# A change to a kernel

A Trainium2 kernel in Tile. Each change is traced through the code before it is run; then its result is given, and at the end why.

## The inputs

From the reference program:

~~~python
D_MODEL = 1024
BATCH = 1
SEQ = 256
DEPTH = 2
N_MIXERS = 2
EPS = 1e-6
NEG_INF = -1e30
FORCE_SCORE = 1e9
N_HEADS = 16
HEAD_DIM = 64
N_KV_GROUPS = 4
HEADS_PER_GROUP = N_HEADS // N_KV_GROUPS
ATTN_WIDTH = N_HEADS * HEAD_DIM
KV_WIDTH = N_KV_GROUPS * HEAD_DIM
CMP_BLOCK = 32
CMP_STRIDE = 16
CMP_HIDDEN = 256
SEL_BLOCK = 64
SEL_TOPK = 16
WINDOW = 512
Q_BLOCK = 64
NSA_IN = ATTN_WIDTH + 6 * KV_WIDTH + 3 * N_HEADS + ATTN_WIDTH
SSM_WIDTH = D_MODEL
SSM_GROUP = 16
SSM_GROUPS = SSM_WIDTH // SSM_GROUP
SSM_STATE = 64
SCAN_CHUNK = 128
DT_MIN = 1e-3
DT_MAX = 1e-1
kernel_name = "nsa_s5_interleaved_hybrid"
_drawn_inputs = setup_inputs
def setup_inputs(seed: int = 0) -> dict:
    key = jax.random.key(seed)
    kx, k0, k1, k2, k3, kf = jax.random.split(key, 6)
    inputs = {'x': jax.random.normal(kx, (BATCH, SEQ, D_MODEL), jnp.float32)}
    inputs.update(_nsa_params(k0, 'l0_'))
    inputs.update(_s5_params(k1, 'l1_'))
    inputs.update(_nsa_params(k2, 'l2_'))
    inputs.update(_s5_params(k3, 'l3_'))
    inputs['final_norm'] = 1.0 + _normal(kf, (D_MODEL,), 0.02)
    return inputs
def setup_inputs(seed=0):
    import zlib
    import numpy as np
    out = dict(_drawn_inputs(seed))
    spreads = {}
    factors = {'l0_norm': 7.493,
     'l0_cmp_k_pe': 8.0,
     'l0_cmp_v_pe': 43.676,
     'l1_norm': 29.292,
     'l1_log_dt': 31.216,
     'l1_lambda_re': 64.0,
     'l1_lambda_im': 30.536,
     'l1_b_re': 43.296,
     'l1_b_im': 43.048,
     'l1_c_re': 43.824,
     'l1_c_im': 43.752,
     'final_norm': 7.304}
    for name, (base, spread) in spreads.items():
        noise = np.random.default_rng([zlib.crc32(name.encode()), seed]).standard_normal(out[name].shape)
        drawn = base * np.exp(spread * noise) if base else spread * noise
        out[name] = __import__('jax').numpy.asarray(drawn.astype(out[name].dtype))
    for name, factor in factors.items():
        out[name] = (out[name] * factor).astype(out[name].dtype)
    return out
~~~

## The kernel

This version passes the check below. Parts that the changes do not touch are left out, as marked.

~~~python
import math
from contextlib import ExitStack
import concourse.bass as bass
import concourse.tile as tile
from concourse import mybir
from concourse._compat import with_exitstack
F32 = mybir.dt.float32
F32R = mybir.dt.float32r
I32 = mybir.dt.int32
AF = mybir.ActivationFunctionType
ALU = mybir.AluOpType
AX = mybir.AxisListType
PSUM = bass.MemoryType.PSUM
P = 128
S = 256
D = 1024
KT = D // P
EPS = 1e-6
NQ, NK = 2, 2
G0 = 4
R0 = 4
NB = 16
L = 8
NCH = S // L
GS = 64
# ... lines 26 to 33 stand in the diff
WCOL = {"ck": 1024, "cv": 1280, "k0": 1536, "v0": 1792, "k1": 2048, "v1": 2304}
PRE = "k0 k1 v0 v1 gt ck cv q0"
FILL = "q1 q1 m q1 q1 m q1 q1 m q1 q1 m m m m m c z0 q2 z1 q3 z2 z3"
RATES = (4, 3)
SLOT_L = [4 * lh + l4 for l4 in range(4) for lh in range(2)]
def _slope(h):
    return 2.0 ** (-8.0 * (h + 1) / 16.0)
@with_exitstack
def kernel_body(
# ... lines 43 to 46 left out
    w_in0: bass.AP,
# ... lines 48 to 69 left out
):
    nc = tc.nc
    V, A, PL, T = nc.vector, nc.scalar, nc.gpsimd, nc.tensor
    def dump(name, ap):
        if dbg is not None and name in dbg:
            nc.sync.dma_start(dbg[name], ap)
    const = ctx.enter_context(tc.tile_pool(name="const", bufs=1))
    wp = ctx.enter_context(tc.tile_pool(name="wp", bufs=2))
    actp = ctx.enter_context(tc.tile_pool(name="actp", bufs=4))
# ... lines 79 to 81 left out
    def ps_phase(name, bufs):
        if "cm" in phase:
            phase["cm"].__exit__(None, None, None)
        phase["cm"] = tc.tile_pool(name=name, bufs=1, space=PSUM, reuse_waits="tile")
        phase["pool"] = phase["cm"].__enter__()
        phase["bufs"] = bufs
    def bank(tag="b1", bufs=None):
        return phase["pool"].tile([P, 512], F32, tag=tag, name=tag, bufs=bufs or phase["bufs"])
# ... lines 90 to 96 left out
    def raw_tile(shape, name="raw"):
        return wp.tile(shape, F32, tag="raw", name=name, bufs=4)
    xin = actp.tile([P, NQ, D], F32, tag="actT", name="xin")
# ... lines 100 to 103 left out
    ident = const.tile([P, P], F32, name="ident")
    PL.memset(ident, 1.0)
    PL.affine_select(ident, ident, pattern=[[-1, P]], compare_op=ALU.is_equal,
                     fill=0.0, base=0, channel_multiplier=1)
    ones = const.tile([P, P], F32, name="ones")
    PL.memset(ones, 1.0)
    s5 = ctx.enter_context(tc.tile_pool(name="s5", bufs=1))
    ep = s5.tile([P, GS, L, 16], F32, name="ep")
# ... lines 112 to 137 left out
    for t_, v_ in ((sgn, -1.0), (nsg, 1.0)):
        PL.memset(t_[0:64], v_)
        PL.memset(t_[64:128], -v_)
    PL.memset(b1c[:, GS], 0.0)
    tb_, ba, bb = (ep[:, 8 * i:8 * i + 8].rearrange("p g l c -> p (g l) c") for i in range(3))
    cnat = ep[:, 24:32].rearrange("p t l c -> p t (l c)").rearrange("p t (r q) -> p t r q", r=2)
    def s5_loads():
        nc.scalar.dma_start(ba[0:64], b_re.rearrange("g p c -> p g c"))
        nc.scalar.dma_start(ba[64:128], b_im.rearrange("g p c -> p g c"))
        for i, cc in enumerate((c_re, c_im)):
            nc.scalar.dma_start(cnat[:, :, i], cc.rearrange("(t g) c p -> (g c) t p", t=8))
    hooks = []
    def tick():
        for f in hooks:
            f()
    ahead = {}
    lo_eng = [PL, PL, V, V]
    def load_w(w, k0, nk, c0, n):
        raw = raw_tile([P, nk, n])
        nc.sync.dma_start(raw, w[k0 * P:(k0 + nk) * P, c0:c0 + n].rearrange("(k p) c -> p k c", p=P))
        return raw
# ... lines 159 to 177 stand in the diff
    def proj_T_steps(dsts, w, c0, m, xh, xl):
        n = m * len(dsts)
        nk = min(KT, 1024 // n)
        for k0 in range(0, KT, nk):
            wh, wl = stream(w, k0, nk, c0, n)
            tick()
            for i in range(nk):
                k = k0 + i
                for e, dst in enumerate(dsts):
                    a = wh[:, i, e * m:(e + 1) * m]
                    b = wl[:, i, e * m:(e + 1) * m]
                    T.matmul(dst, a, xh[:, k], start=(k == 0 and e == 0), stop=False)
                    T.matmul(dst, a, xl[:, k], start=False, stop=False)
                    T.matmul(dst, b, xh[:, k], start=False, stop=(k == KT - 1 and e == len(dsts) - 1))
                yield
    def proj_T(*a):
        for _ in proj_T_steps(*a):
            pass
    def proj_N_steps(dsts, w, c0, n, xh, xl, one_bank=False):
        nk = 1024 // n
        for k0 in range(0, KT, nk):
            wh, wl = stream(w, k0, nk, c0, n)
            tick()
            for j, dst in enumerate(dsts):
                for i in range(nk):
                    k = k0 + i
                    a = xh[:, k, j * P:(j + 1) * P]
                    b = xl[:, k, j * P:(j + 1) * P]
                    T.matmul(dst, a, wh[:, i], start=(k == 0 and not (one_bank and j > 0)), stop=False)
                    T.matmul(dst, a, wl[:, i], start=False, stop=False)
                    T.matmul(dst, b, wh[:, i], start=False, stop=(k == KT - 1 and not (one_bank and j == 0)))
            yield
# ... lines 210 to 215 stand in the diff
        yield
        yi = smp.tile([P, 1], I32, tag="rs_i", name="rs_i")
        V.tensor_scalar(yi, v.bitcast(I32), -0.5, float(0x5F3759DF), op0=ALU.mult, op1=ALU.add)
        yield
        y, c = yi.bitcast(F32), 1.0
        t = smp.tile([P, 1], F32, tag="rs_t", name="rs_t")
# ... lines 222 to 229 left out
    def rsqrt_mean(ss, part=None):
        out_ = []
        for _ in rsqrt_steps(ss, out_, part):
            pass
        return out_
    def row_bcast(r, c, dst, dg):
        V.tensor_scalar(dg, ident, r, c, op0=ALU.mult, op1=ALU.mult)
        T.matmul(dst, ones, dg, start=True, stop=True)
    g0c = const.tile([P, KT], F32, name="g0c")
    FIRST = [WCOL[n] for n in PRE.split()[:2]]
    for c_ in range(2):
        prefetch(w_in0, 4 * c_, 4, FIRST[0], 256)
    nc.sync.dma_start(ldt, log_dt.unsqueeze(1))
    nc.sync.dma_start(lre, lam_re)
    nc.sync.dma_start(lim, lam_im)
    for c_ in range(2):
        prefetch(w_in0, 4 * c_, 4, FIRST[1], 256)
    xn = actp.tile([P, KT, S], F32, tag="actT", name="xn")
    sqs = xn.rearrange("p (j k) s -> p j (k s)", j=NQ)
# ... lines 249 to 268 stand in the diff
        for r in (rq[1], rq[0]) * 12:
            next(r, None)
        for j in range(NQ):
# ... lines 272 to 288 stand in the diff
    nc.sync.dma_start(rows[24:40], pe_v.rearrange("(k l) d -> k (l d)", l=2))
    nc.sync.dma_start(rows[0:8], n1.rearrange("(k p) -> k p", p=P))
    nc.sync.dma_start(rows[40:48], d_skip.rearrange("(k g) c -> k (g c)", k=8))
    d4 = d_skip.rearrange("(k j u) c -> u k j c", k=8, j=4)
    r4 = rows[48:56].rearrange("k (j u c) -> k u j c", j=4, u=2)
# ... lines 294 to 296 left out
    bbT.insert(0, (0, actp.tile([P, NB0, P], F32, tag="actT", name="bbT0")))
    MAGIC = 12582912.0
    def vts(o, i, s1, s2=None, op0=ALU.mult, op1=None):
        if op1 is None:
# ... lines 301 to 304 left out
        V.tensor_tensor(o, a, b_, op=op)
    def vstt(o, a, s_, b_, op0, op1):
        V.scalar_tensor_tensor(o, a, s_, b_, op0=op0, op1=op1)
    def ptt(o, a, b_, op=ALU.mult):
        PL.tensor_tensor(o, a, b_, op=op)
# ... lines 310 to 315 left out
    def chain_gen():
# ... lines 317 to 322 left out
        vts(kf, kf, MAGIC, op0=ALU.subtract)
# ... lines 324 to 338 left out
        V.reciprocal(den, den)
# ... lines 340 to 399 left out
    def s5_gen():
        for hf in range(2):
            A.activation(bb[64 * hf:64 * hf + 64], ba[64 - 64 * hf:128 - 64 * hf], AF.Copy)
        yield
        pT = prm.tile([P, 7, GS], F32, name="pT")
# ... lines 405 to 426 left out
        for hf in range(2):
            vts(pair[64 * hf:64 * hf + 64],
                pT[64 * hf:64 * hf + 64, 4:7].rearrange("p q (t u i) -> p u q t i", u=2, i=4)[:, hf], 1.0)
        pr, pi = pw[:, 0], pw[:, 1]
        c0 = prm.tile([P, 4, GS], F32, name="c0")
# ... lines 432 to 486 left out
        bp = tc.tile_pool(name="bbp", bufs=1, side="right", reuse_waits="tile")
        sh_ld["bp"] = bp
        bbT.append((NB0 + NB1, bp.__enter__().tile([P, GS - NB0 - NB1, P], F32, name="bbT2")))
        xm = tc.tile_pool(name="xn", bufs=1, side="right", reuse_waits="tile")
# ... lines 491 to 521 left out
        V.tensor_tensor(i16, ident[:, 0:16], ident[:, 16:32], op=ALU.add)
        for q in range(2, 8):
            V.tensor_tensor(i16, i16, ident[:, 16 * q:16 * q + 16], op=ALU.add)
        dkv = dk.rearrange("p (a u) c -> p u a c", u=2)
        for u in range(2):
            V.tensor_tensor(dkv[:, u], i16.unsqueeze(1).to_broadcast([P, 8, 16]),
                            colsT[:, 40 + 8 * u:48 + 8 * u].unsqueeze(2).to_broadcast([P, 8, 16]), op=ALU.mult)
        yield
        for q in range(4):
            kb = bg_bank().rearrange("p (a c) -> p a c", c=P)
            for i4 in range(4):
                for j in range(4):
                    i8 = 4 * q + i4
                    g = 8 * (i8 // 2) + 2 * j + i8 % 2
                    T.matmul(kb[32 * j:32 * j + 32, i4], b1c[:, g:g + 2].rearrange("p g c -> p (g c)"),
                             ep[:, g].rearrange("p l c -> p (l c)"), start=True, stop=True,
                             tile_position=(0, 32 * j))
            ks_ = slice(4 * q, 4 * q + 4)
            A.activation(kt_[:, ks_], kb, AF.Copy)
# ... lines 541 to 550 left out
    att = tc.tile_pool(name="att", bufs=1, reuse_waits="tile")
    atp = att.__enter__()
    dist = atp.tile([P, S], F32, name="dist")
    PL.iota(dist, pattern=[[-1, S]], base=P, channel_multiplier=1, allow_small_or_imprecise_dtypes=True)
    PL.affine_select(dist, dist, pattern=[[-1, S]], compare_op=ALU.is_ge, fill=1e34,
                     base=P, channel_multiplier=1)
    valid = atp.tile([P, 1], F32, name="valid")
    PL.memset(valid, 1.0)
    PL.affine_select(valid, valid, pattern=[[0, 1]], compare_op=ALU.is_ge, fill=0.0,
                     base=-31, channel_multiplier=1)
    cdist = atp.tile([P, NQ, NB], F32, name="cdist")
    PL.iota(cdist, pattern=[[P, NQ], [-16, NB]], base=0, channel_multiplier=1,
            allow_small_or_imprecise_dtypes=True)
    PL.tensor_scalar(cdist, cdist, -15.5, None, op0=ALU.add)
    cbias = atp.tile([P, NQ, 16, NB], F32, name="cbias")
    slopes = atp.tile([P, 16], F32, name="slopes")
    for h in range(16):
        PL.memset(slopes[:, h:h + 1], -_slope(h))
    for j in range(NQ):
        PL.tensor_tensor(cbias[:, j], cdist[:, j].unsqueeze(1).to_broadcast([P, 16, NB]),
                         slopes.unsqueeze(2).to_broadcast([P, 16, NB]), op=ALU.mult)
    for j in range(NQ):
        PL.affine_select(cbias[:, j], cbias[:, j], pattern=[[0, 16], [-16, NB]], compare_op=ALU.is_ge,
                         fill=-1e30, base=j * P - 31, channel_multiplier=1)
    kcT = atp.tile([P, G0, 32], F32, name="kcT")
    PL.memset(kcT, 0.0)
# ... lines 577 to 585 stand in the diff
    pr_cm = tc.tile_pool(name="psr", bufs=1, space=PSUM, side="right", reuse_waits="tile")
    prp = pr_cm.__enter__()
    def su_bank():
        return prp.tile([P, 512], F32, tag="su", name="su", bufs=2)
    x3 = x2.rearrange("(n j l) d -> j l n d", j=2, l=4)
    zcol = 2608
    def fm():
        return bank("b1", 2).rearrange("p (e s) -> p e s", e=2)
    blk = [bbT[0][1][:, 8 * kv:8 * kv + 8].rearrange("p g x -> p (g x)").rearrange("p (l g n) -> p l g n", l=16, g=G0)
           for kv in range(2)]
    w2 = ozf[:, 0:2].rearrange("p k s -> p (k s)").rearrange("p (v t u d) -> p v t u d", v=2, t=2, u=2)
    hidTv4 = ozf[:, 2:4].rearrange("p k s -> p (k s)").rearrange("p (t g r n) -> p t g r n", t=2, g=G0, r=R0)
    hid = ozf[:, 4]
    hidT = ozf[:, 5].rearrange("p (t v x) -> p t v x", t=2, v=2)
    gT = ozf[0:48, 6]
# ... lines 601 to 607 stand in the diff
            for lp in range(2):
                src = bk[64 * gp:64 * gp + 64, e]
                o = blk[kv][64 * lp:64 * lp + 64, :, g, 0:NB - 1]
                win = bass.AP(tensor=src.tensor, offset=src.offset + lp,
                              ap=[src.ap[0], [2, 16], [16, NB - 1]])
                V.tensor_tensor(o, win, pe[64 * lp:64 * lp + 64].unsqueeze(2).to_broadcast([64, 16, NB - 1]),
                                op=ALU.add)
    def mlp_steps():
        hidp = bank("cm", 1)
        for hf in range(4):
            raws = []
            for w1 in (w1_k, w1_v):
                raws.append(raw_tile([P, 4, 256]))
                nc.sync.dma_start(raws[-1], w1.rearrange("(k p) c -> p k c", p=P)[:, hf * 4:hf * 4 + 4])
            if hf == 0:
                for kv, w, dups in ((0, w2_k, 2), (1, w2_v, 1)):
                    for dup in range(dups):
                        nc.sync.dma_start(w2[:, kv, :, dup], w.rearrange("(t p) d -> p t d", p=P))
            for i in range(4):
                lp = hf * 4 + i
                for kv in range(2):
                    T.matmul(hidp[64 * kv:64 * kv + 64, :256], blk[kv][:, lp].rearrange("p g n -> p (g n)"),
                             raws[kv][:, i], start=(lp == 0), stop=(lp == 15))
                if i % 2:
                    yield
        A.activation(hid, hidp[:, :256], AF.Tanh, scale=0.5)
        V.scalar_tensor_tensor(hid, hid, 1.0, hidp[:, :256], op0=ALU.add, op1=ALU.mult)
        dump("hid", hid)
    def cmp_steps():
        b = bank("cm", 1)
        for t in range(2):
            T.transpose(b[:, t * P:(t + 1) * P], hid[:, t * P:(t + 1) * P], ident)
        V.tensor_copy(hidT.rearrange("p t v x -> p (t v x)"), b[:, :256])
        b = bank("cm", 1)
        for t in range(2):
            T.matmul(b[:, :G0 * NB], w2[:, 0, t].rearrange("p u d -> p (u d)"), hidT[:, t, 0],
                     start=(t == 0), stop=(t == 1))
        V.tensor_scalar(kcT[:, :, 0:NB], b[:, :G0 * NB].rearrange("p (g n) -> p g n", n=NB), 0.5, None, op0=ALU.mult)
        dump("kcT", kcT)
        V.tensor_reduce(vm, ident[:R0 * NB, :R0 * NB].rearrange("p (r n) -> p r n", n=NB), axis=AX.X, op=ALU.add)
        V.tensor_scalar(vm, vm, 0.5, None, op0=ALU.mult)
        for t in range(2):
            V.tensor_copy(hidTv4[:, t], hidT[:, t, 1].rearrange("p (g n) -> p g n", n=NB).unsqueeze(2)
                          .to_broadcast([P, G0, R0, NB]))
        yield
        b = bank("cm", 1)
        for g in range(G0):
            for t in range(2):
                T.matmul(b[:R0 * NB, g * 64:g * 64 + 64], hidTv4[:, t, g].rearrange("p r n -> p (r n)"),
                         w2[:, 1, t, 0], start=(t == 0), stop=(t == 1))
        for r in range(R0):
            V.tensor_scalar(vc2[:, :, r], b[:R0 * NB, :256].rearrange("p (g d) -> p g d", g=G0), vm[:, r:r + 1],
                            None, op0=ALU.mult)
        dump("vc2", vc2)
# ... lines 662 to 668 stand in the diff
                A.activation(kh[64 * hf:64 * hf + 64, gp::2, br], src, AF.Copy)
# ... lines 670 to 696 stand in the diff
        for hf in range(2):
            A.activation(qts[hf][hs], bk[64 * hf:64 * hf + 64], AF.Copy)
        for hf in range(2):
            V.tensor_tensor(qts[hf][ls], bk[64 * hf:64 * hf + 64], qts[hf][hs].bitcast(F32), op=ALU.subtract)
# ... lines 701 to 707 stand in the diff
        z_of[g] = z2
    kinds = {"c": c_steps, "k": k_steps, "v": v_steps, "q": q_steps, "z": z_steps}
    gens, done = {}, set()
    def gen_of(name):
        if name == "gt":
# ... lines 713 to 720 left out
    def step(name):
# ... lines 722 to 724 left out
        n_steps[name] = n_steps.get(name, 0) + 1
        next(g, None)
        if n_steps[name] == STEPS.get(name, KT):
# ... lines 728 to 732 left out
    for i, name in enumerate(PRE.split()):
        if i == 1:
            b = bank("cm", 1)
            T.transpose(b[:, :56], rows, ident[:56, :56])
            V.tensor_copy(colsT, b[:, :56])
# ... lines 738 to 745 stand in the diff
    while "params" not in sh_ld:
        adv(1)
    aw = tc.tile_pool(name="aw", bufs=1, reuse_waits="tile")
    awp = aw.__enter__()
    def cmp_branch(g, qs):
        b = bank("cm", 1)
        for r in range(R0):
            T.matmul(b[32 * r:32 * r + 32, :S], kcT[:, g], qs[r % 2][:, r // 2].bitcast(F32), start=True, stop=True,
                     tile_position=(0, 32 * r))
        sct = awp.tile([P, S], F32, tag="sct", name="sct", bufs=1)
        V.tensor_copy(sct, b[:, :S])
        b = bank("cm", 1)
        for j in range(NQ):
            T.transpose(b[:, j * P:(j + 1) * P], sct[:, j * P:(j + 1) * P], ident)
        sc = awp.tile([P, NQ, R0, NB], F32, tag="sc", name="sc", bufs=2)
# ... lines 761 to 763 left out
        V.tensor_reduce(mx, sc, axis=AX.X, op=ALU.max)
        V.tensor_tensor(sc, sc, mx.unsqueeze(3).to_broadcast([P, NQ, R0, NB]), op=ALU.subtract)
        A.activation(sc, sc, AF.Exp)
        sm = smp.tile([P, NQ, R0], F32, tag="sm", name="sm")
        V.tensor_reduce(sm, sc, axis=AX.X, op=ALU.add)
        V.tensor_scalar(sm, sm, 1e-30, None, op0=ALU.max)
        V.reciprocal(sm, sm)
        V.tensor_tensor(sm, sm, gate[:, :, 4 * g:4 * g + 4], op=ALU.mult)
        V.tensor_tensor(sc, sc, sm.unsqueeze(3).to_broadcast([P, NQ, R0, NB]), op=ALU.mult)
        return sc
    def cmp_transpose(sc):
        b = bank("cm", 1)
        for j in range(NQ):
            T.transpose(b[:R0 * NB, j * P:(j + 1) * P], sc[:, j].rearrange("p r n -> p (r n)"), ident)
# ... lines 778 to 870 stand in the diff
        if not oz_hl:
            oz_hl.extend(actp.tile([P, KT, S], F32R, tag="actT", name=n) for n in ("ozh", "ozl"))
        for ht in hts:
            A.activation(oz_hl[0][:, ht], ozf[:, ht], AF.Copy)
            V.tensor_tensor(oz_hl[1][:, ht], ozf[:, ht], oz_hl[0][:, ht].bitcast(F32), op=ALU.subtract)
    fill = FILL.split()
    seq = []
    for name in fill:
        seq += [name] * (1 if fill.count(name) > 1 else STEPS.get(name, KT))
    units = [(g, pr, u) for g in range(G0) for pr in range(2) for u in range(3)]
    owed = 0.0
    pairs, cmps, pcT = {}, {}, {}
    def fill_next():
        if seq:
            step(seq.pop(0))
    def fill_until(key):
        while key not in done:
# ... lines 888 to 894 left out
    def stage_s(n):
        if n < len(units):
            g, pr, u = units[n]
            if u == 0:
                if pr == 0:
                    fill_until(f"q{g}")
                pairs[g, pr] = Pair(g, pr)
            pairs[g, pr].scores(u)
    ungated = []
    gated = set()
    out0 = {"k": 0, "owed": 0.0}
    def out_some():
# ... lines 907 to 909 left out
        while out0["owed"] >= 1.0 and out0["k"] < 6 and out0["k"] + 1 in gated:
            out0["owed"] -= 1.0
            out_step()
    def out_step():
        k = out0["k"]
        oz_split((k, k + 1))
        if k == 0:
            out0["b"] = [bank("b1", 2) for _ in range(NQ)]
            lo_eng[:] = [PL]
            out0["gen"] = proj_N_steps(out0["b"], w_out0, 0, 512, oz_hl[0], oz_hl[1])
        next(out0["gen"])
# ... lines 921 to 933 stand in the diff
            if c in cmps and c not in pcT:
                pcT[c] = cmp_transpose(cmps[c])
                return
        c = len(cmps)
        if c < G0 and "c" in done and f"q{c}" in done and (c <= g or (c == g + 1 and pr == 1 and u > 0)):
# ... lines 939 to 949 stand in the diff
    stage_s(0)
    for n, (g, pr, u) in enumerate(units):
        stage_s(n + 1)
        adv(PACE)
        fill_some(n)
        out_some()
        cmp_ready(n)
        gate_ready()
# ... lines 958 to 961 left out
        pairs[g, pr].transposes(u)
# ... lines 963 to 965 left out
    with tc.manual_schedule(engines={E_.PE}):
# ... lines 967 to 971 left out
        gate_ready()
# ... lines 973 to 981 left out
    tm = sl.tile([P, GS, L, 16], F32, name="tm")
# ... lines 983 to 989 left out
    PL.tensor_copy(rho, pair[:, 0].unsqueeze(2).to_broadcast([P, 32, NCH]))
    PL.memset(rho[:, :, 0], 0.0)
    PL.memset(tm, 0.0)
    def toep_gen():
        kt_ = sh_ld["kt"]
        for s_, l_ in enumerate(SLOT_L):
# ... lines 996 to 1017 left out
            xp1[cc] = actp.tile([P, 2, 4, S], F32R, tag="actT", name="xp1")
# ... lines 1019 to 1053 left out
    tab = actp.tile([P, 2, 32, NCH], F32, tag="actT", name="tab")
# ... lines 1055 to 1083 left out
    def v_half(hg):
# ... lines 1085 to 1087 left out
        for q in range(2):
            vt = bank().rearrange("p (t x) -> p t x", t=4)
            for t in range(4):
                for i in range(4):
                    g = 32 * hg + 16 * q + 4 * t + i
                    bt_, gi = bb_part(g)
                    T.matmul(vt[32 * i:32 * i + 32, t], ut[:, g], bt_[:, gi], start=True, stop=True,
                             tile_position=(0, 32 * i))
# ... lines 1096 to 1115 left out
    def scan_half(hg):
# ... lines 1117 to 1120 left out
        c_, s_, r_, w_ = (fl(t[:, gs]) for t in (ct, st, rho, w0))
        a, b_, w2_ = fl(sre), fl(sim), fl(w2a)
        V.tensor_tensor(a, vrf, c_, op=ALU.mult)
        V.tensor_tensor(w_, vif, s_, op=ALU.mult)
        V.tensor_tensor(a, a, w_, op=ALU.add)
        V.tensor_tensor(b_, vif, c_, op=ALU.mult)
        V.tensor_tensor(w2_, vrf, s_, op=ALU.mult)
        V.tensor_tensor(b_, b_, w2_, op=ALU.subtract)
        V.tensor_tensor_scan(a, r_, a, 0.0, ALU.mult, ALU.add)
        V.tensor_tensor_scan(b_, r_, b_, 0.0, ALU.mult, ALU.add)
        V.tensor_tensor(fl(xa), c_, a, op=ALU.mult)
        V.tensor_tensor(w_, s_, b_, op=ALU.mult)
        PL.tensor_tensor(b_, c_, b_, op=ALU.mult)
        V.tensor_tensor(w2_, s_, a, op=ALU.mult)
        for hf in range(2):
            src = slice(64 * hf, 64 * hf + 64)
            ts = slice(4 * hg, 4 * hg + 4)
            def part(t):
# ... lines 1139 to 1149 left out
        V.tensor_tensor(uh, uh, rcolT.unsqueeze(1).to_broadcast([P, 32, NCH]), op=ALU.mult)
# ... lines 1151 to 1157 left out
    for c2 in range(4):
        zb = bank().rearrange("p (e s) -> p e s", e=2)
        proj_T([zb[:, 0], zb[:, 1]], w_in1, D + 256 * c2, P, xh1, xl1)
        if c2 == 0:
# ... lines 1162 to 1168 left out
            wk = ctx.enter_context(tc.tile_pool(name="wk", bufs=1, reuse_waits="tile"))
            z2 = wk.tile([P, KT, S], F32, name="z2b")
        zs = wk.tile([P, 2, S], F32, tag="zs", name="zs", bufs=1)
        V.tensor_tensor(zs, zb, rrow.unsqueeze(1).to_broadcast([P, 2, S]), op=ALU.mult)
        zt = z2[:, 2 * c2:2 * c2 + 2]
        A.activation(zt, zs, AF.Tanh, scale=0.5)
        V.scalar_tensor_tensor(zt, zt, 1.0, zs, op0=ALU.add, op1=ALU.mult)
    dump("xf", xf)
    lo_eng[:] = [PL, PL, V]
    yh = actp.tile([P, KT, S], F32R, tag="actT", name="yh")
    yl = actp.tile([P, KT, S], F32R, tag="actT", name="yl")
# ... lines 1180 to 1197 left out
    gh2 = actp.tile([P, KT, S], F32R, tag="actT", name="gh2")
    gl2 = actp.tile([P, KT, S], F32R, tag="actT", name="gl2")
# ... lines 1200 to 1203 left out
        A.activation(sg, gbk, AF.Tanh, scale=0.5)
# ... lines 1205 to 1207 left out
        V.scalar_tensor_tensor(sg, gak, 0.25, sg, op0=ALU.mult, op1=ALU.mult)
# ... lines 1209 to 1213 left out
    A.activation(gf, gf, AF.Copy, scale=RSQRT_C)
# ... lines 1215 to 1217 left out
    def piece(i, src):
        j, c0, c1 = pieces[i]
# ... lines 1220 to 1242 left out
    dst = [b0, bank()[:, :256], bank2()[:, 0, :256]]
    ws = []
    def mm(i, ch):
        j, c0, c1 = pieces[2 + i]
        wh, wl = ws[ch]
# ... lines 1248 to 1276 left out
def kernel(**inputs):
# ... lines 1278 to 1284 left out
    for name in _INS:
        a = _np.ascontiguousarray(inputs[name])
        arrays[f"in_{name}_dram"] = a
        args.append(nc.dram_tensor(f"in_{name}_dram", a.shape, _mybir.dt.from_np(a.dtype), kind="ExternalInput").ap())
    for i, (shape, dtype) in enumerate(_OUTS):
        dt = _mybir.dt.from_np(_np.dtype(dtype))
        args.append(nc.dram_tensor(f"out_{i}_dram", shape, dt, kind="ExternalOutput").ap())
# ... lines 1292 to 1295 left out
~~~

## The check

Each version is built for the chip and then run in the instruction-level simulator with its race detector on. The run must end, and the outputs must be finite and agree with the reference within bounds. A version can fail by a data race, a semaphore race, a deadlock, NaN or inf, wrong values, a read of memory that it has not written, or a refusal by the build. The simulator fills memory that was never written with NaN and refuses most reads of bytes that still belong to an earlier tile. Tile gives a tile its slot at its first write; tiles of one tag take their slots in the order in which the code first writes them, while other ready work may be reordered; a deadlock over slots is found when the kernel is built.

## Change 1, to the kernel above

~~~diff
--- before.py
+++ after.py
@@ -26,8 +26,6 @@
 NB0 = 16
 NB1 = 24
 PACE = 3
-LOI = 4
-LOA = ["V"]
 RSQRT_C = -1.0 / 8192.0
 CHOFF = 300
 BGOFF = 0
@@ -159,19 +157,12 @@
     def prefetch(w, k0, nk, c0, n):
         ahead[(w.tensor.name, k0, c0)] = load_w(w, k0, nk, c0, n)
     def stream(w, k0, nk, c0, n):
-        raw = ahead.pop((w.tensor.name, k0, c0), None)
-        if isinstance(raw, tuple):
-            return raw
-        if raw is None:
-            raw = load_w(w, k0, nk, c0, n)
-        return split(raw)
-    def split(raw, eng=None):
+        return split(load_w(w, k0, nk, c0, n))
+    def split(raw):
         nk, n = raw.shape[1], raw.shape[2]
         hi = wp.tile([P, nk, n], F32R, tag="wh", name="wh", bufs=3)
         lo = wp.tile([P, nk, n], F32R, tag="wl", name="wl", bufs=3)
         A.activation(hi, raw, AF.Copy)
-        if eng is not None:
-            return (hi, lo), lambda: eng.tensor_tensor(lo, raw, hi.bitcast(F32), op=ALU.subtract)
         lo_eng.append(lo_eng.pop(0))
         lo_eng[-1].tensor_tensor(lo, raw, hi.bitcast(F32), op=ALU.subtract)
         return hi, lo
@@ -210,6 +201,31 @@
     def proj_N(*a):
         for _ in proj_N_steps(*a):
             pass
+    def raw_stream(w, k0, nk, c0, n):
+        raw = ahead.pop((w.tensor.name, k0, c0), None)
+        return load_w(w, k0, nk, c0, n) if raw is None else raw
+    def proj0_T_steps(dsts, c0, m):
+        n = m * len(dsts)
+        nk = min(KT, 1024 // n)
+        for k0 in range(0, KT, nk):
+            w = raw_stream(w_in0, k0, nk, c0, n)
+            tick()
+            for i in range(nk):
+                k = k0 + i
+                for e, dst in enumerate(dsts):
+                    T.matmul(dst, w[:, i, e * m:(e + 1) * m], xn[:, k], start=(k == 0 and e == 0),
+                             stop=(k == KT - 1 and e == len(dsts) - 1))
+                yield
+    def proj0_N(dsts, c0, n):
+        nk = 1024 // n
+        for k0 in range(0, KT, nk):
+            w = raw_stream(w_in0, k0, nk, c0, n)
+            tick()
+            for j, dst in enumerate(dsts):
+                for i in range(nk):
+                    k = k0 + i
+                    T.matmul(dst, xn[:, k, j * P:(j + 1) * P], w[:, i], start=(k == 0 and j == 0),
+                             stop=(k == KT - 1 and j == len(dsts) - 1))
     def rsqrt_steps(ss, out_, part=None):
         v = smp.tile([P, 1], F32, tag="rs_v", name="rs_v")
         V.tensor_scalar(v, ss, 1.0 / D, EPS if part is None else part, op0=ALU.mult, op1=ALU.add)
@@ -249,20 +265,14 @@
     bts = [bank().rearrange("p (k s) -> p k s", k=2) for _ in range(KT // 2)]
     rb, gb0 = bank(), bank()
     rrow = const.tile([P, S], F32, name="rrow")
-    xh0 = actp.tile([P, KT, S], F32R, tag="actT", name="xh")
-    xl0 = actp.tile([P, KT, S], F32R, tag="actT", name="xl")
     E_ = mybir.EngineType
     with tc.manual_schedule(engines={E_.DVE, E_.Pool, E_.Activation}):
-        los, sums, ys = [], [], [[], []]
+        sums, ys = [], [[], []]
         for j in range(NQ):
             sums.append(smp.tile([P, 1], F32, tag="ss", name="ss"))
             A.activation(sqs[:, j], xin[:, j], AF.Square, accum_out=sums[j])
             for k in range(KT):
                 T.transpose(bts[k // 2][:, k % 2, j * P:(j + 1) * P], xin[:, j, k * P:(k + 1) * P], ident)
-        for c_ in range(2):
-            key = (w_in0.tensor.name, 4 * c_, FIRST[0])
-            ahead[key], f = split(ahead[key], (PL, V)[c_])
-            los.append(f)
         rq = [rsqrt_steps(sums[j], ys[j]) for j in range(NQ)]
         for _ in range(6):
             next(rq[0])
@@ -272,17 +282,10 @@
             row_bcast(*ys[j], rb[:, j * P:(j + 1) * P], sqs[:, j, 0:P])
         T.transpose(gb0[:, :KT], nrow, ident[:KT, :KT])
         V.tensor_copy(g0c, gb0[:, :KT])
-        los[0]()
         V.tensor_copy(rrow, rb[:, :S])
         for k in range(KT):
             V.scalar_tensor_tensor(xn[:, k], bts[k // 2][:, k % 2], g0c[:, k:k + 1], rrow,
                                    op0=ALU.mult, op1=ALU.mult)
-            A.activation(xh0[:, k], xn[:, k], AF.Copy)
-            PL.tensor_tensor(xl0[:, k], xn[:, k], xh0[:, k].bitcast(F32), op=ALU.subtract)
-        los[1]()
-        key = (w_in0.tensor.name, 0, FIRST[1])
-        ahead[key], f = split(ahead[key], V)
-        f()
         s5_loads()
     rows = const.tile([56, P], F32, name="rows")
     nc.sync.dma_start(rows[8:24], pe_k.rearrange("(k l) d -> k (l d)", l=2))
@@ -577,9 +580,11 @@
     vc2 = atp.tile([R0 * NB, G0, R0, 64], F32, name="vc2")
     vm = atp.tile([R0 * NB, R0], F32, name="vm")
     kh = atp.tile([P, G0, 2, S], F32R, name="kh")
-    kl = atp.tile([P, 2, 2, S], F32R, name="kl")
+    kl = atp.tile([P, G0, 2, S], F32R, name="kl")
+    for g in range(G0):
+        PL.memset(kl[64 - 64 * (g // 2):128 - 64 * (g // 2), g].bitcast(F32), 0.0)
     vsw = atp.tile([P, NK, 2, 256], F32, name="vsw")
-    ginv = atp.tile([P, NQ, 3, 16], F32, name="ginv")
+    ginv = atp.tile([P, NQ, 8, 2, 2], F32, name="ginv")
     gate = atp.tile([P, NQ, 16], F32, name="gate")
     ozf = actp.tile([P, KT, S], F32, tag="actT", name="ozf")
     ps_phase("psb2", 2)
@@ -601,7 +606,7 @@
     def c_steps(kv):
         V.memset(blk[kv][:, :, :, NB - 1], 0.0)
         bk = fm()
-        yield from proj_T_steps([bk[:, 0], bk[:, 1]], w_in0, 1024 + 256 * kv, P, xh0, xl0)
+        yield from proj0_T_steps([bk[:, 0], bk[:, 1]], 1024 + 256 * kv, P)
         pe = colsT[:, 8 + 16 * kv:24 + 16 * kv]
         for g in range(G0):
             e, gp = g // 2, g % 2
@@ -662,7 +667,7 @@
         yield
     def k_steps(br):
         bk = fm()
-        yield from proj_T_steps([bk[:, 0], bk[:, 1]], w_in0, 1536 + 512 * br, P, xh0, xl0)
+        yield from proj0_T_steps([bk[:, 0], bk[:, 1]], 1536 + 512 * br, P)
         for gp in range(2):
             src = bk[64 * gp:64 * gp + 64]
             for hf in range(2):
@@ -670,27 +675,30 @@
         for gp in range(2):
             for e in range(2):
                 hs = slice(64 * e, 64 * e + 64)
-                V.tensor_tensor(kl[hs, gp, br], bk[64 * gp:64 * gp + 64, e], kh[hs, 2 * e + gp, br].bitcast(F32),
-                                op=ALU.subtract)
+                V.tensor_tensor(kl[hs, 2 * e + gp, br], bk[64 * gp:64 * gp + 64, e],
+                                kh[hs, 2 * e + gp, br].bitcast(F32), op=ALU.subtract)
     def v_steps(br):
         bk = fm()
-        proj_N([bk[:, 0], bk[:, 1]], w_in0, 1792 + 512 * br, 256, xh0, xl0, True)
+        proj0_N([bk[:, 0], bk[:, 1]], 1792 + 512 * br, 256)
         A.activation(vsw[:, :, br], bk, AF.Copy)
         yield
     def g_steps():
         b = bank("b1", 2)
-        yield from proj_T_steps([b[:48, :256]], w_in0, 2560, 48, xh0, xl0)
+        yield from proj0_T_steps([b[:48, :256]], 2560, 48)
         A.activation(gT, b[:48, :256], AF.Exp, scale=-1.0)
         b = bank("cm", 1)
         for j in range(NQ):
             T.transpose(b[:, j * 48:(j + 1) * 48], gT[:, j * P:(j + 1) * P], ident[:48, :48])
-        V.tensor_scalar(ginv.rearrange("p j b h -> p (j b h)"), b[:, :96], 1.0, None, op0=ALU.add)
-        V.reciprocal(gate, ginv[:, :, 0])
+        gv = b[:, :96].rearrange("p (j b h) -> p j b h", j=NQ, b=3)
+        V.tensor_scalar(gate, gv[:, :, 0], 1.0, None, op0=ALU.add)
+        for br in range(2):
+            V.tensor_scalar(ginv[:, :, :, br], gv[:, :, 1 + br].rearrange("p j (r h) -> p j r h", h=2), 1.0, None, op0=ALU.add)
+        V.reciprocal(gate, gate)
         V.tensor_scalar(gate[:, 0], gate[:, 0], valid[:, 0:1], None, op0=ALU.mult)
     qs_of, z_of = {}, {}
     def q_steps(g):
         bk = fm()
-        yield from proj_T_steps([bk[:, 0], bk[:, 1]], w_in0, 256 * g, P, xh0, xl0)
+        yield from proj0_T_steps([bk[:, 0], bk[:, 1]], 256 * g, P)
         hs = slice(64 * (g // 2), 64 * (g // 2) + 64)
         ls = slice(64 - 64 * (g // 2), 128 - 64 * (g // 2))
         qts = [atp.tile([P, 2, S], F32R, tag="qs", name="qs", bufs=4) for hf in range(2)]
@@ -701,7 +709,7 @@
         qs_of[g] = qts
     def z_steps(g):
         zb = fm()
-        yield from proj_T_steps([zb[:, 0], zb[:, 1]], w_in0, zcol + 256 * g, P, xh0, xl0)
+        yield from proj0_T_steps([zb[:, 0], zb[:, 1]], zcol + 256 * g, P)
         z2 = awp.tile([P, 2, S], F32, tag="z2", name="z2", bufs=2)
         A.activation(z2, zb, AF.Tanh, scale=0.5)
         V.scalar_tensor_tensor(z2, z2, 1.0, zb, op0=ALU.add, op1=ALU.mult)
@@ -738,8 +746,6 @@
             hooks.append(lambda: adv(1))
         if i == 3:
             hooks.append(lambda: adv(1))
-        if i == LOI:
-            lo_eng[:] = [{"V": V, "PL": PL}[e] for e in LOA]
         while name not in done:
             step(name)
     hooks.clear()
@@ -778,93 +784,78 @@
         pcT = awp.tile([R0 * NB, S], F32, tag="pcT", name="pcT", bufs=2)
         V.tensor_copy(pcT, b[:R0 * NB, :S])
         return pcT
+    wvs, b8s = {}, {}
     class Pair:
         def __init__(self, g, pr):
             self.g, self.pr = g, pr
-            self.hs = slice(64 * (g // 2), 64 * (g // 2) + 64)
             self.nm = smp.tile([P, NQ, 2, 2], F32, tag="nm", name="nm", bufs=3)
             self.su = smp.tile([P, NQ, 2, 2], F32, tag="su", name="su", bufs=3)
             self.b8, self.pt, self.pT = [None] * 2, [None] * 3, [None] * 3
         def scores(self, u):
-            g, hs = self.g, self.hs
+            g = self.g
             sb = su_bank()
             heads = (0, 1) if u == 0 else (u - 1,)
             j, nk = (0, P) if u == 0 else (1, S)
             w = 2 * nk
             for i, hf in enumerate(heads):
-                q = qs_of[g][hf][:, self.pr]
+                q = qs_of[g][hf][:, self.pr, j * P:(j + 1) * P]
                 o = sb[:, i * w:(i + 1) * w].rearrange("p (b k) -> p b k", b=2)
-                T.matmul(o, q[:, j * P:(j + 1) * P], kh[:, g, :, 0:nk], start=True, stop=False)
-                T.matmul(o, q[hs, j * P:(j + 1) * P], kl[hs, g % 2, :, 0:nk], start=False, stop=True)
+                T.matmul(o, q, kh[:, g, :, 0:nk], start=True, stop=False)
+                T.matmul(o, q, kl[:, g, :, 0:nk], start=False, stop=True)
             if u == 0:
+                if self.pr == 0:
+                    b8s[g] = wp.tile([P, 2, 2, S], F32, tag="wl", name="b8", bufs=3)
                 for hf in range(2):
-                    self.b8[hf] = awp.tile([P, S], F32, tag="b8", name="b8", bufs=4)
+                    self.b8[hf] = b8s[g][:, self.pr, hf]
                     A.activation(self.b8[hf], dist, AF.Copy, scale=-8.0 * _slope(4 * g + 2 * self.pr + hf))
-            pt = awp.tile([P, 4, P], F32, tag="pt", name="pt", bufs=2)
+            pt = awp.tile([P, 4, P], F32, tag="pt", name="pt", bufs=3)
             self.pt[u] = pt
-            parts = []
             for i, hf in enumerate(heads):
                 for br in range(2):
                     o = pt[:, (2 * i + br) * nk // P:(2 * i + br + 1) * nk // P]
-                    parts.append((o, self.su[:, j, hf, br:br + 1]))
                     V.tensor_tensor_reduce(o.rearrange("p t k -> p (t k)"),
                                            sb[:, i * w + br * nk:i * w + (br + 1) * nk],
                                            self.b8[hf][:, S - nk:S], -0.125, 3e38,
                                            ALU.add, ALU.min, self.nm[:, j, hf, br:br + 1])
                     A.activation(o, o, AF.Exp, scale=-1.0, bias=self.nm[:, j, hf, br:br + 1],
-                                 accum_out=self.su[:, j, hf, br:br + 1])
-            h = 4 * g + 2 * self.pr + heads[0]
-            su = self.su[:, j, heads[0]:heads[-1] + 1]
-            V.scalar_tensor_tensor(su, su, 1e-30, ginv[:, j, 1:3, h:h + len(heads)].rearrange("p b h -> p h b"),
-                                   op0=ALU.max, op1=ALU.mult)
-            V.reciprocal(su, su)
-            for o, r in parts:
-                V.tensor_scalar(o, o, r, None, op0=ALU.mult)
+                                 accum_out=self.su[:, j, br, hf:hf + 1])
         def transposes(self, u):
             tb = bank("tu", 1)
             for i in range(4):
                 T.transpose(tb[:, i * P:(i + 1) * P], self.pt[u][:, i], ident)
             self.pT[u] = awp.tile([P, 4, P], F32, tag="pT", name="pT", bufs=3)
             A.activation(self.pT[u].rearrange("p a q -> p (a q)"), tb, AF.Copy)
-        def values(self, u, pcT):
-            g, pr = self.g, self.pr
-            def pv(hf, j, br, kt, first=False, last=False):
-                if j == 0:
-                    p_ = self.pT[0][:, 2 * hf + br]
-                else:
-                    p_ = self.pT[1 + hf][:, 2 * br + kt]
-                T.matmul(self.ob[64 * hf:64 * hf + 64, j * P:(j + 1) * P], vsw[:, kt, br, 64 * g:64 * g + 64], p_,
-                         start=first, stop=last, tile_position=(0, 64 * hf))
+        def values(self, u):
+            g = self.g
             if u == 0:
                 self.ob = bank("ob", 1)
-                self.whole = pcT is not None
-                if self.whole:
-                    self.compressed(self.ob, pcT, False)
+            ob = self.ob.rearrange("p (j b h d) -> p j b h d", j=NQ, b=2, h=2)
+            j = 0 if u == 0 else 1
+            for hf in (0, 1) if u == 0 else (u - 1,):
                 for br in range(2):
-                    for hf in range(2):
-                        pv(hf, 0, br, 0, first=(br == 0 and not self.whole))
-            elif u == 2:
+                    for kt in range(j + 1):
+                        p_ = self.pT[0][:, 2 * hf + br] if u == 0 else self.pT[u][:, 2 * br + kt]
+                        T.matmul(ob[:, j, br, hf], p_, vsw[:, kt, br, 64 * g:64 * g + 64],
+                                 start=(u == 0 and hf == 0 and br == 0), stop=(u == 2 and br == 1 and kt == 1))
+        def weighted(self):
+            V.scalar_tensor_tensor(self.su, self.su, 1e-30, ginv[:, :, 2 * self.g + self.pr], op0=ALU.max, op1=ALU.mult)
+            su = self.su.rearrange("p j b h -> p (j b h)")
+            V.reciprocal(su, su)
+            if self.pr == 0:
+                wvs[self.g] = wp.tile([P, 2, NQ, 2, P], F32, tag="wh", name="wv", bufs=3)
+            self.wv = wvs[self.g][:, self.pr]
+            V.tensor_tensor(self.wv.rearrange("p j b (h d) -> p (j b h) d", h=2),
+                            self.ob.rearrange("p (x d) -> p x d", d=64),
+                            su.unsqueeze(2).to_broadcast([P, 8, 64]), op=ALU.mult)
+        def gated(self, pcT, z2):
+            b = bank("cm", 1)
+            T.matmul(b[:, :S], vc2[:, self.g, 2 * self.pr:2 * self.pr + 2].rearrange("p h d -> p (h d)"), pcT,
+                     start=True, stop=False)
+            for j in range(NQ):
                 for br in range(2):
-                    for kt in range(2):
-                        for hf in range(2):
-                            pv(hf, 1, br, kt, last=(br == 1 and kt == 1))
-        def compressed(self, ob, pcT, last):
-            pr = self.pr
-            T.matmul(ob[:, :S], vc2[:, self.g, 2 * pr:2 * pr + 2].rearrange("p h d -> p (h d)"), pcT,
-                     start=True, stop=last)
-        def aside(self):
-            i = 2 * self.g + self.pr
-            part = ozf[:, 6 + i] if i < 2 else awp.tile([P, S], F32, tag="part", name="part", bufs=2)
-            A.activation(part, self.ob[:, :S], AF.Copy)
-            self.ob = part
-        def complete(self, pcT):
-            b = bank("cm", 1)
-            self.compressed(b, pcT, True)
-            V.tensor_tensor(self.ob, b[:, :S], self.ob, op=ALU.add)
-            self.whole = True
-        def gated(self, z2):
+                    T.matmul(b[:, j * P:(j + 1) * P], self.wv[:, j, br], ident, start=False, stop=(j == 1 and br == 1))
             V.scalar_tensor_tensor(ozf[:, 2 * self.g + self.pr].rearrange("p (l n) -> p l n", l=L),
-                                   self.ob[:, :S].rearrange("p (n l) -> p l n", l=L), 0.5,
+                                   b[:, :S].rearrange("p (n l) -> p l n", l=L), 0.5,
                                    z2[:, self.pr].rearrange("p (n l) -> p l n", l=L), op0=ALU.mult, op1=ALU.mult)
     oz_hl = []
     def oz_split(hts):
@@ -921,13 +912,10 @@
         out0["k"] = k + 2
     def stage_v(n):
         g, pr, u = units[n]
-        pairs[g, pr].values(u, pcT.get(g))
+        pairs[g, pr].values(u)
         if u == 2:
-            p_ = pairs[g, pr]
-            ungated.append(p_)
-            if not p_.whole or g not in z_of:
-                p_.aside()
-            gate_ready()
+            pairs[g, pr].weighted()
+            ungated.append(pairs[g, pr])
     def cmp_ready(n):
         g, pr, u = units[n]
         for c in range(G0):
@@ -939,11 +927,9 @@
             cmps[c] = cmp_branch(c, qs_of[c])
     def gate_ready():
         for p_ in list(ungated):
-            if not p_.whole and p_.g in pcT:
-                p_.complete(pcT[p_.g])
-            if p_.whole and p_.g in z_of:
+            if p_.g in pcT and p_.g in z_of:
                 ungated.remove(p_)
-                p_.gated(z_of[p_.g])
+                p_.gated(pcT[p_.g], z_of[p_.g])
                 gated.add(2 * p_.g + p_.pr)
     fill_some(0)
     fill_some(0)
~~~

### Trace

1. The diff, hunk by hunk.
- `LOI`, `LOA` and their use in the PRE loop go.
- `stream` no longer looks in `ahead`; `split` loses `eng`.
- New `raw_stream`, `proj0_T_steps`, `proj0_N`: F32 matmuls of `raw` tiles (tag "raw", 4 slots) against `xn`.
- `xh0`, `xl0` (two "actT" slots of 4) and their splits go.
- `kl` becomes [P,4,2,256] with half of its partitions memset per g; `ginv` becomes [P,2,8,2,2].
- The c, k, v, g, q and z steps use the new projections; `g_steps` fills `gate` and `ginv` separately.
- `Pair`: `b8` moves to tag "wl", `wv` is new in tag "wh", "pt" gets 3 slots, `values` puts queries on partitions, `weighted` is new, and `gated` accumulates in "cm". `stage_v` and `gate_ready` follow.

2. Do the prefetched keys match? `FIRST` is [1536, 2048]. `k_steps(0)` has n=256, so nk=4 and k0=0,4. It pops (w_in0,0,1536) and (w_in0,4,1536); `k_steps(1)` pops the two at 2048. Each prefetch loaded four k rows at 4*c_. `v_steps` has nk=1024//256=4. `g_steps` has n=48 and nk=min(8,21)=8, giving a [P,8,48] tile. All agree.

3. Can the raw slots lock up, now that a tile is held through its matmuls? Four prefetches fill 4 slots. The fifth (v0) waits for k0's first tile, whose readers stand earlier. In FILL, q1 holds A over steps 1 to 4; the first m takes two tiles B, C and finishes them on the second m. q1 step 5 takes D after A is done, and the third m takes E, F. At most three are live in code order. Every reader of an older tile is emitted before the write that needs its slot. No cycle.

4. Is `xn` intact for all readers? `sqs` is a view of xn; the Squares write it and `row_bcast` uses `sqs[:, j, 0:P]` as dg. The loop writes `xn[:, k]` for k=0..7 afterwards, and Tile orders that after the ones-matmul reading dg. The remaining readers are projections up to z3. In "actT", first writes go xin, xn, then ozf and bbT0 in the two slots formerly xh and xl. ozh and ozl take the slots of xin and xn. Earlier they waited for xh and xl, whose last readers were also the z3 projections. The wait has the same last event.

5. Are the matmul results right? In `proj0_T_steps`, start is only at k=0,e=0; e=1 writes other columns of that bank with bits cleared, so it overwrites, then adds for k=1..7. The PSUM page allows first_mm on the first matmul of a bank only, for disjoint columns. `proj0_N` does the same with j: for k0=0, j=0 runs i=0..3, then j=1 starts with clear bits. No second start clears j=0. F32 times F32 needs no lo part.

6. kl halves: memset covers partitions 64:128 for g=0,1 and 0:64 for g=2,3. `k_steps` writes `kl[hs, 2*e+gp, br]`: e=0 gives 0:64 for g=0,1; e=1 gives 64:128 for g=2,3. All bytes for both br are written. In `scores`, full q holds hi in hs and lo in ls. kh holds hi in both halves, giving qhi·khi + qlo·khi; kl adds qhi·klo + qlo·0. That equals the earlier sum. The memset goes through `.bitcast(F32)` into an F32R tile read by an F32R matmul; zero is exact in either form. Whether the builder objects to that producer dtype is not something the Trainium skill says, so a small refusal risk stays.

7. ginv: head h=4g+2pr+hf=2r+hf with r=2g+pr. `gv[:, :, 1+br]` split as (r h) goes to `ginv[:, :, :, br]`, so `ginv[:, :, 2g+pr]` is [P,j,br,hf]. su is written by accum_out at `[:, j, br, hf]`, the same order. u=0 fills j=0 for both hf; u=1,2 fill j=1. All 8 elements exist at u==2, when `weighted` runs. `gate` gets 1+exp, then a reciprocal, then valid on j=0, as before.

8. `values`: ob is viewed as 2·2·2·64=512 columns, exactly one bank. u=0: hf=0,br=0 starts; the three other j=0 blocks overwrite clear bits. u=1: j=1,hf=0, kt=0 overwrites and kt=1 adds. u=2: likewise for hf=1. The pT index for u=0 is 2hf+br, matching pt chunk 2i+br; for u≥1 it is 2br+kt, matching br·2+kt. lhsT is [key, query] and rhs [key,64], giving [query,64]. TensorE matmuls start and complete in program order, and same-bank PE work keeps queue order, so the start comes first.

9. `weighted`: su flattened (j b h) multiplies ob viewed as (x d), x=(j b h). wv has the same order with (h d) inside. There is one PSUM input on VectorE, and the output is in SBUF. The [P,8,64] shapes agree. ob's single slot is released by this read before the next pair's start.

10. `gated`: vc2 slice (64 partitions, 128 columns) by pcT starts 256 columns of "cm"; then wv[:, j, br] by ident adds its transpose [(h d), q] for each j, br. Bits are set on every column, so these accumulate. Rows 64hf+d agree with the old layout. z2 is in SBUF, so there is one PSUM input again.

11. Do "wh", "wl", "z2" and "pcT" lock up by longer lives? Each wv is 2·2·2·128·4 = 4096 bytes and each b8s tile 2·2·256·4 = 4096, equal to the existing tags. The fill list has roughly 66 steps at 3 to 4 per unit, so z0 ends near unit 7, z1 near 12, z2 near 17. wvs[0] appears near unit 3, wvs[1] near 9, wvs[2] near 15, wvs[3] near 21. At most two live, plus an output chunk consumed in the same `next`. b8s[g] lives for units 6g to 6g+5, one at a time in code order. pcT[2] follows the gating of g=0, and pcT[3] (unit 17 at the earliest) follows z1. The body of `fill_some` is left out, so these are estimates, with margin.

12. Is the last pair gated, now that `stage_v` does not call `gate_ready`? A `gate_ready()` stands in the manual PE block after left-out lines 967 to 971. Where the last `stage_v` is called is not printed. A late call would leave ozf[:,7] unwritten; nothing shown indicates it.

13. Space: kl adds 4 KiB and ginv drops 128 bytes; in aw, b8 frees 4 KiB, part frees 2 KiB, pt adds 2 KiB. Once aw is open, the sum falls by 128 bytes. Before that, att is 3968 bytes larger beside pools whose lines are left out, so no total can be formed. Left-out prefetches, if any, would only be loaded twice.

14. Weighing: layouts, flags and slot orders all close. The riskiest new access is the read of `self.ob` by `weighted` after one start for eight column blocks, closed by `start=(u == 0 and hf == 0 and br == 0)` with disjoint columns. The remaining doubts are the bitcast memset, the space before aw and the unseen tail. The forecast is a pass.

Verdict before the run: it passes the check (chance of passing: 78 in 100).

### Result

The version passed the check. It also gave the right result on a Trainium2 chip.

## Why change 1 passed

A near version was refused by the build:

~~~text
AssertionError: matmul: the stationary operand (lhsT) lowers to [[512, 128], [128, 2], [1, 64]], which must be a [K, M] pattern with exactly one free dimension (got 3 dims including the partition dim); slice or rearrange lhsT so its free dims merge (the compiler back end: "RHS AP can only have one free dimension")
  line 1274, in kernel: kernel_body(tc, *args)
  line 938, in kernel_body: gate_ready()
  line 927, in gate_ready: p_.gated(pcT[p_.g], z_of[p_.g])
  line 851, in gated: T.matmul(b[:, j * P:(j + 1) * P], self.wv[:, j, :, br], ident, start=False, stop=(br == 1))
~~~

From that version to this one (the hunks that bear on the fault; 14 others are left out):

~~~diff
--- before.py
+++ after.py
@@ -582,5 +585,5 @@
         PL.memset(kl[64 - 64 * (g // 2):128 - 64 * (g // 2), g].bitcast(F32), 0.0)
     vsw = atp.tile([P, NK, 2, 256], F32, name="vsw")
-    ginv = atp.tile([P, NQ, 16, 2], F32, name="ginv")
+    ginv = atp.tile([P, NQ, 8, 2, 2], F32, name="ginv")
     gate = atp.tile([P, NQ, 16], F32, name="gate")
     ozf = actp.tile([P, KT, S], F32, tag="actT", name="ozf")
@@ -690,5 +693,5 @@
         V.tensor_scalar(gate, gv[:, :, 0], 1.0, None, op0=ALU.add)
         for br in range(2):
-            V.tensor_scalar(ginv[:, :, :, br], gv[:, :, 1 + br], 1.0, None, op0=ALU.add)
+            V.tensor_scalar(ginv[:, :, :, br], gv[:, :, 1 + br].rearrange("p j (r h) -> p j r h", h=2), 1.0, None, op0=ALU.add)
         V.reciprocal(gate, gate)
         V.tensor_scalar(gate[:, 0], gate[:, 0], valid[:, 0:1], None, op0=ALU.mult)
@@ -815,5 +819,5 @@
                                            ALU.add, ALU.min, self.nm[:, j, hf, br:br + 1])
                     A.activation(o, o, AF.Exp, scale=-1.0, bias=self.nm[:, j, hf, br:br + 1],
-                                 accum_out=self.su[:, j, hf, br:br + 1])
+                                 accum_out=self.su[:, j, br, hf:hf + 1])
         def transposes(self, u):
             tb = bank("tu", 1)
@@ -826,5 +830,5 @@
             if u == 0:
                 self.ob = bank("ob", 1)
-            ob = self.ob.rearrange("p (j h b d) -> p j h b d", j=NQ, b=2, h=2)
+            ob = self.ob.rearrange("p (j b h d) -> p j b h d", j=NQ, b=2, h=2)
             j = 0 if u == 0 else 1
             for hf in (0, 1) if u == 0 else (u - 1,):
@@ -832,13 +836,14 @@
                     for kt in range(j + 1):
                         p_ = self.pT[0][:, 2 * hf + br] if u == 0 else self.pT[u][:, 2 * br + kt]
-                        T.matmul(ob[:, j, hf, br], p_, vsw[:, kt, br, 64 * g:64 * g + 64],
-                                 start=(u == 0 and hf == 0 and br == 0), stop=(kt == j))
+                        T.matmul(ob[:, j, br, hf], p_, vsw[:, kt, br, 64 * g:64 * g + 64],
+                                 start=(u == 0 and hf == 0 and br == 0), stop=(u == 2 and br == 1 and kt == 1))
         def weighted(self):
-            h = 4 * self.g + 2 * self.pr
-            V.scalar_tensor_tensor(self.su, self.su, 1e-30, ginv[:, :, h:h + 2], op0=ALU.max, op1=ALU.mult)
-            su = self.su.rearrange("p j h b -> p (j h b)")
+            V.scalar_tensor_tensor(self.su, self.su, 1e-30, ginv[:, :, 2 * self.g + self.pr], op0=ALU.max, op1=ALU.mult)
+            su = self.su.rearrange("p j b h -> p (j b h)")
             V.reciprocal(su, su)
-            self.wv = awp.tile([P, NQ, 2, 2, 64], F32, tag="wv", name="wv", bufs=5)
-            V.tensor_tensor(self.wv.rearrange("p j h b d -> p (j h b) d"),
+            if self.pr == 0:
+                wvs[self.g] = wp.tile([P, 2, NQ, 2, P], F32, tag="wh", name="wv", bufs=3)
+            self.wv = wvs[self.g][:, self.pr]
+            V.tensor_tensor(self.wv.rearrange("p j b (h d) -> p (j b h) d", h=2),
                             self.ob.rearrange("p (x d) -> p x d", d=64),
                             su.unsqueeze(2).to_broadcast([P, 8, 64]), op=ALU.mult)
@@ -849,5 +854,5 @@
             for j in range(NQ):
                 for br in range(2):
-                    T.matmul(b[:, j * P:(j + 1) * P], self.wv[:, j, :, br], ident, start=False, stop=(br == 1))
+                    T.matmul(b[:, j * P:(j + 1) * P], self.wv[:, j, br], ident, start=False, stop=(j == 1 and br == 1))
             V.scalar_tensor_tensor(ozf[:, 2 * self.g + self.pr].rearrange("p (l n) -> p l n", l=L),
                                    b[:, :S].rearrange("p (n l) -> p l n", l=L), 0.5,
~~~

The likeliest place to break was the transpose back in `gated`, where `self.wv[:, j, br]` is the stationary operand. The near version laid `wv` out as `[P, NQ, 2, 2, 64]` in the order j, h, b, d. Its `self.wv[:, j, :, br]` skips over the other branch, giving `[[512, 128], [128, 2], [1, 64]]`: 64 elements, a step of 128, 64 more. These two free dims cannot merge, and the builder refused them.

The rule comes from the message: lhsT must be a [K, M] pattern with exactly one free dimension.

Here `wvs[self.g]` is `[P, 2, NQ, 2, P]`, with b outside and (h d) as the last dim. By count, `self.wv[:, j, br]` is `[[1024, 128], [1, 128]]`, one free dim.

The new order must hold everywhere. `accum_out=self.su[:, j, br, hf:hf + 1]`, `ginv[:, :, 2 * self.g + self.pr]`, the `ob` view "p (j b h d)" and the (j b h) view in `weighted` all agree, so each weight meets its own 64 columns.

PSUM flags also hold. `start` falls only on the first block of `ob`, and the other seven write disjoint columns whose bits are clear. In "cm" the vc2 matmul starts all 256 columns before the wv matmuls add.

The trace in hindsight. Steps 7 to 10 decided it by matching the j, b, h order through `su`, `ginv`, `ob` and `wv`. Step 10 did not test whether the stationary operand has one free dim, which the near version failed; its "adds its transpose [(h d), q]" only implies the contiguous 128 columns. Recounted: `kl` +4096 bytes, `ginv` -128, and the `aw` pool -4096, so -128 net, as step 13 says. The result settles the doubts about the bitcast memset, the space before `aw` and the unseen tail. Steps 11 and 12 rested on left-out lines, and so did step 4's assignment of "actT" slots and step 13's guess on prefetches.

To carry over. When a matmul takes a slice of a multi-dimensional tile as its stationary operand, write out the slice's steps and check that its free dims merge into one. If the layout is reordered for that, follow the new order through every tile combined with it.
